# A change to a kernel

A Trainium2 kernel in Tile for eight cores. Each change is traced through the code before it is run; then its result is given, and at the end why.

## The inputs

From the reference program:

~~~python
D_MODEL = 1024
BATCH = 1
SEQ = 256
DEPTH = 2
GRID_W = 64
NA_HEADS = 4
NA_HEAD_DIM = 64
NA_KH = 8
NA_KW = 16
NA_QB = 16
MLA_HEADS = 4
MLA_Q_LORA = 256
MLA_KV_LORA = 128
MLA_NOPE = 64
MLA_ROPE = 32
MLA_V = 64
GQA_HEADS = 8
GQA_KV_HEADS = 2
GQA_HEAD_DIM = 64
N_BRANCHES = 3
FFN_HIDDEN = -(-8 * D_MODEL // (3 * 256)) * 256
Q_BLOCK = 128
ROPE_THETA = 10000.0
AXIAL_THETA = 10000.0
NORM_EPS = 1e-6
N_MOD = 6
kernel_name = "hybrid_na_mla_gqa_encoder"
_drawn_inputs = setup_float32
def setup_float32(seed: int = 0) -> dict:
    key = jax.random.key(0)
    ks = jax.random.split(key, 24)
    f32 = jnp.float32
    def w(k, shape, fan_in):
        return jax.random.normal(k, shape, f32) * fan_in ** -0.5
    def gain(k, shape):
        return 1.0 + 0.02 * jax.random.normal(k, shape, f32)
    L, D = DEPTH, D_MODEL
    return {
        "x": jax.random.normal(ks[0], (BATCH, SEQ, D), f32),
        "c": jax.random.normal(ks[1], (BATCH, D), f32),
        "ada_w": w(ks[2], (L, D, N_MOD * D), D),
        "ada_b": 0.02 * jax.random.normal(ks[3], (L, N_MOD * D), f32),
        "norm_mix_g": gain(ks[4], (L, D)),
        "norm_ffn_g": gain(ks[5], (L, D)),
        "w_in": w(ks[6], (L, D, _in_cols()), D),
        "na_rpb": 0.1 * jax.random.normal(ks[7], (L, NA_HEADS, 2 * NA_KH - 1, 2 * NA_KW - 1), f32),
        "mla_q_norm_g": gain(ks[8], (L, MLA_Q_LORA)),
        "mla_kv_norm_g": gain(ks[9], (L, MLA_KV_LORA)),
        "mla_w_uq": w(ks[10], (L, MLA_Q_LORA, MLA_HEADS * (MLA_NOPE + MLA_ROPE)), MLA_Q_LORA),
        "mla_w_ukv": w(ks[11], (L, MLA_KV_LORA, MLA_HEADS * (MLA_NOPE + MLA_V)), MLA_KV_LORA),
        "gqa_q_norm_g": gain(ks[12], (L, GQA_HEAD_DIM)),
        "gqa_k_norm_g": gain(ks[13], (L, GQA_HEAD_DIM)),
        "w_br_na": w(ks[14], (L, NA_HEADS * NA_HEAD_DIM, D), NA_HEADS * NA_HEAD_DIM),
        "w_br_mla": w(ks[15], (L, MLA_HEADS * MLA_V, D), MLA_HEADS * MLA_V),
        "w_br_gqa": w(ks[16], (L, GQA_HEADS * GQA_HEAD_DIM, D), GQA_HEADS * GQA_HEAD_DIM),
        "w_out": w(ks[17], (L, D, D), D),
        "ffn_w_gate_up": w(ks[18], (L, D, 2 * FFN_HIDDEN), D),
        "ffn_w_down": w(ks[19], (L, FFN_HIDDEN, D), FFN_HIDDEN),
        "final_norm_g": gain(ks[20], (D,)),
    }
def setup_float32(seed=0):
    import zlib
    import numpy as np
    out = dict(_drawn_inputs(seed))
    spreads = {}
    factors = {'norm_mix_g': 6.47,
     'norm_ffn_g': 3.02,
     'na_rpb': 4.574,
     'mla_q_norm_g': 8.0,
     'mla_kv_norm_g': 8.0,
     'gqa_q_norm_g': 8.0,
     'gqa_k_norm_g': 8.0,
     'final_norm_g': 2.969}
    for name, (base, spread) in spreads.items():
        noise = np.random.default_rng([zlib.crc32(name.encode()), seed]).standard_normal(out[name].shape)
        drawn = base * np.exp(spread * noise) if base else spread * noise
        out[name] = __import__('jax').numpy.asarray(drawn.astype(out[name].dtype))
    for name, factor in factors.items():
        out[name] = (out[name] * factor).astype(out[name].dtype)
    return out
def setup_inputs():
    return {k: jnp.asarray(v).astype(jnp.bfloat16) for k, v in setup_float32(0).items()}
~~~

## The kernel

This version passes the check below. Parts that the changes do not touch are left out, as marked.

~~~python
import numpy as np
import ml_dtypes
from concourse import mybir
import concourse.bass as bass
BF = mybir.dt.bfloat16
F16 = mybir.dt.float16
F32 = mybir.dt.float32
ACT = mybir.ActivationFunctionType
ALU = mybir.AluOpType
AX = mybir.AxisListType
ALL8 = ("core_a", "core_b", "hbm")
L, S, D = 2, 256, 1024
FH = 352
EPS = 1e-6
C_QN, C_QG, C_CQ, C_CKV, C_KR, C_KG, C_KN, C_VG, C_VN = 0, 64, 192, 448, 576, 608, 672, 736, 800
WCOLS = 864
XS = 1.0 / 16
def input_shard_spec():
    return {
        "c": (None, ALL8),
        "ada_w": (None, ALL8, None),
        "w_br_na": (None, None, ALL8),
        "w_br_mla": (None, None, ALL8),
        "w_br_gqa": (None, None, ALL8),
        "w_out": (None, None, ALL8),
        "ffn_w_down": (None, None, ALL8),
    }
def _tables():
# ... lines 29 to 33 left out
    def group(pos):
        ang = (pos[:, None].astype(np.float32) * inv[None, :].astype(np.float32)).astype(np.float64)
        c, s = np.cos(ang), np.sin(ang)
        return np.concatenate([c, c], 1), np.concatenate([-s, s], 1)
    ct, st = group(pos_t)
# ... lines 39 to 59 left out
    m = np.tile(vflip, (2, 4)).astype(np.float32)
# ... lines 61 to 69 left out
def kernel(tc, ins, outs):
    nc = tc.nc
    ins = {k: v if isinstance(v, bass.AP) else v[:] for k, v in ins.items()}
    pe, dve, act, pool_e, sp = nc.tensor, nc.vector, nc.scalar, nc.gpsimd, nc.sync
# ... lines 74 to 79 left out
    with contextlib.ExitStack() as es:
        cp = es.enter_context(tc.sbuf_pool(name="cp", bufs=1))
        wk = es.enter_context(tc.sbuf_pool(name="wk", bufs=1))
        pp = es.enter_context(tc.psum_pool(name="pp", bufs=1))
        ET = mybir.EngineType
        es.enter_context(tc.manual_schedule(engines={ET.Activation, ET.PE, ET.DVE, ET.Pool, ET.SP}))
        def bank(i, shape, dt=F32, name="bk"):
            return pp.tile(shape, dt, name=name, tag=f"b{i}")
        def dma(out, in_, eng=None):
            in_ = in_ if isinstance(in_, bass.AP) else in_[:]
            (eng or sp).dma_start(out=out, in_=in_)
        def tables(name):
            act.preload_act_table_set(name)
        SILU, LNEXP = "silu_and_others", "natural_log_exp_and_others"
        xn = cp.tile([128, 2, D], BF, name="xn")
# ... lines 95 to 97 left out
        HC = (118, 117, 117)
# ... lines 99 to 103 left out
        ccol = cp.tile([128, 1], BF, name="ccol")
        dma(ccol[:], ins["c"].rearrange("o d -> d o"))
        ij = cp.tile([128, 2, 128], BF, name="ij")
        dma(ij[:], ij_d[:])
        adap = []
        def load_ada(l, q):
            adap.append(cp.tile([128, 2048], BF, name=f"ada{l}{q}", tag="adap", bufs=5))
            n = 1024 if l + q == 0 else 512
            for o in range(0, 2048, n):
                dma(adap[-1][:, o:o + n], ins["ada_w"][l][:, 2048 * q + o:2048 * q + o + n])
        load_ada(0, 0)
        vec = cp.tile([128, 2, 128], BF, name="vec")
# ... lines 116 to 132 left out
        gr = cp.tile([1, 2, L, 64], BF, name="gr")
# ... lines 134 to 137 left out
        ones = cp.tile([128, 512], BF, name="ones")
        dve.memset(ones[:], 1.0)
        ones32 = cp.tile([128, 128], F32, name="ones32")
        dve.memset(ones32[:], 1.0)
        epst = cp.tile([128, 2], F32, name="epst")
        dve.memset(epst[:, 0:1], EPS)
        dve.memset(epst[:, 1:2], EPS * XS * XS)
        def warm(n):
            ps = bank(7, [128, 512])
            for _ in range(n):
                pe.matmul(ps[:], lhsT=ones[:, 0:128], rhs=ones[:], start=True, stop=True)
# ... lines 149 to 154 left out
        def load_attn(l, qs):
            W = ins["w_in"][l].rearrange("(k p) f -> p k f", p=128)
            if wq[l] is None:
                wq[l] = cp.tile([128, 8, WCOLS], BF, name=f"wq{l}")
            w = wq[l]
            t2 = ins["w_in"][l][:, 1696:1952].rearrange("(k p) (t f) -> p k t f", p=128, t=2)
            for q in qs:
                ks = slice(4 * q, 4 * q + 4)
                for s in range(2):
                    k2 = slice(4 * q + 2 * s, 4 * q + 2 * s + 2)
                    dma(w[:, k2, C_CQ:C_CQ + 416], W[:, k2, 768:1184])
                dma(w[:, ks, C_KG:C_KG + 64], t2[:, ks, 0, bass.ds(hk * 64, 64)])
                dma(w[:, ks, C_KN:C_KN + 64], W[:, ks, bass.ds(h * 64 + 256, 64)])
                dma(w[:, ks, C_QN:C_QN + 64], W[:, ks, bass.ds(h * 64, 64)])
                for s in range(1 + l):
                    k2 = slice(4 * q + 2 * s, 4 * q + 2 * s + 4 // (1 + l))
                    dma(w[:, k2, C_QG:C_QG + 128], W[:, k2, bass.ds(h * 128 + 1184, 128)])
        def load_v(l):
            W = ins["w_in"][l].rearrange("(k p) f -> p k f", p=128)
            t2 = ins["w_in"][l][:, 1696:1952].rearrange("(k p) (t f) -> p k t f", p=128, t=2)
            w = wq[l]
            for q in range(1 + l):
                ks = slice(4 * q, 4 * q + 4) if l else slice(0, 8)
                dma(w[:, ks, C_VG:C_VG + 64], t2[:, ks, 1, bass.ds(hk * 64, 64)])
                dma(w[:, ks, C_VN:C_VN + 64], W[:, ks, bass.ds(h * 64 + 512, 64)])
        def load_small(l):
            wukv[l] = cp.tile([128, 128], BF, name=f"wukv{l}")
            dma(wukv[l][:], ins["mla_w_ukv"][l][:, bass.ds(h * 128, 128)])
            wuq[l] = cp.tile([128, 2, 96], BF, name=f"wuq{l}")
            dma(wuq[l][:], ins["mla_w_uq"][l].rearrange("(k p) f -> p k f", p=128)[:, :, bass.ds(h * 96, 96)])
            rb[l] = cp.tile([128, 4, 64], BF, name=f"rb{l}")
            rp = ins["na_rpb"]
            for i in range(2):
                src = bass.AP(rp.tensor, l * 1860 + (5 - i) * 31 - 48,
                              [[465, 4], [62, 2], [1, 64], [31, 4], [1, 64]])
                dma(rb[l][64 * i:64 * i + 64],
                    src[bass.ds(h, 1), bass.ds(hh, 1)].rearrange("a b p r c -> (a b p) r c"))
        def load_gate(l):
            wgt[l] = cp.tile([128, 8, 3, 128], BF, name=f"wgt{l}", tag="wgt")
            W = ins["w_in"][l].rearrange("(k p) f -> p k f", p=128)
            for b in range(3):
                for q in range(2):
                    ks = slice(4 * q, 4 * q + 4)
                    dma(wgt[l][:, ks, b], W[:, ks, bass.ds(spid * 128 + (1952 + 1024 * b), 128)])
        def load_out(l):
            wbn[l] = cp.tile([128, 4, 128], BF, name=f"wbn{l}")
            dma(wbn[l][0:64], ins["w_br_na"][l].rearrange("(h p) f -> p h f", p=64))
            dma(wbn[l][64:128], ins["w_br_mla"][l].rearrange("(h p) f -> p h f", p=64))
            wbg[l] = cp.tile([128, 4, 128], BF, name=f"wbg{l}")
            wg_ = ins["w_br_gqa"][l].rearrange("(h p) f -> p h f", p=128)
            for q in range(2):
                dma(wbg[l][:, 2 * q:2 * q + 2], wg_[:, 2 * q:2 * q + 2])
            wo[l] = cp.tile([128, 8, 128], BF, name=f"wo{l}")
            w_ = ins["w_out"][l].rearrange("(k p) f -> p k f", p=128)
            for q in range(4):
                dma(wo[l][:, 2 * q:2 * q + 2], w_[:, 2 * q:2 * q + 2])
        def load_gu(l, qs):
            if wgu[l] is None:
                wgu[l] = cp.tile([128, 8, 2, FH], BF, name=f"wgu{l}", tag="wgu")
            W = ins["ffn_w_gate_up"][l].rearrange("(k p) f -> p k f", p=128)
            for gq in qs:
                g, q = gq // 4, gq % 4
                ks = slice(2 * q, 2 * q + 2)
                dma(wgu[l][:, ks, g], W[:, ks, bass.ds(spid * FH + 2816 * g, FH)])
        def load_down(l):
            wdn[l] = cp.tile([128, 8, 3, 128], BF, name=f"wdn{l}", tag="big3")
            wd = ins["ffn_w_down"][l].rearrange("(r q) f -> r q f", r=8)
            for q in range(4):
                rs_ = slice(2 * q, 2 * q + 2)
                dma(wdn[l][0:117, rs_].rearrange("p r c f -> p r (c f)"),
                    wd[rs_, 0:351].rearrange("r (n c) f -> n r (c f)", c=3))
            dma(wdn[l][117:118, :, 0], wd[:, 351:352].rearrange("r n f -> n r f"))
        load_attn(0, range(2))
        nat = cp.tile([128, 2, 320], F32, name="nat")
        for q in range(2):
            dma(nat[:, q], nat_d[bass.ds(half, 1)].rearrange("o p t c -> (o p) t c")[:, q])
        xo = cp.tile([128, 2, 128], BF, name="xo")
        dma(xo[:], ins["x"][0].rearrange("(t p) d -> p t d", p=128)[:, :, bass.ds(spid * 128, 128)])
        load_small(0)
        trt = cp.tile([128, 128], F32, name="trt")
        dma(trt[64:128, :], tr_d[bass.ds(half, 1)].rearrange("o p c -> (o p) c"))
        mask = cp.tile([128, 2, 64], BF, name="mask")
# ... lines 237 to 241 left out
        def pair(nm, shape, dt=F16):
            return [cp.tile(shape, dt, name=f"{nm}{l}") for l in range(L)]
        XW = 264
        mod0a = cp.tile([128, 8, 16], F32, name="mod0a")
        mod0b = cp.tile([128, 8, 32], F32, name="mod0b")
        mod1a = cp.tile([128, 8, 16], F32, name="mod1a")
        mod1b = cp.tile([128, 8, 32], F32, name="mod1b")
        both = lambda nm, shape: [cp.tile(shape, F16, name=nm)] * L
# ... lines 250 to 253 left out
        h1 = [cp.tile([128, 8, (XW, 256)[u]], F16, name=f"h1{u}") for u in range(2)]
        sall = [cp.tile([8, 256], F32, name=f"sall{i}") for i in range(3)]
        stok = cp.tile([128, 8, 2], F32, name="stok")
        fin = cp.tile([128, 8, 2, 128], F16, name="fin")
        shared = [mod0a, mod0b, mod1a, mod1b, oall[0], mall[0], xall[0]] + [a[0] for a in aall] + h1 + sall + [stok, fin]
        NS = 23
# ... lines 260 to 262 left out
        def gather(dst, src, pat="R p f -> S p R f"):
            s = cc.sems[next(sem_i)]
            inc = cc.remote_dma_broadcast_einops(dst, src, remote_sem=s, repeat=pat)
            cc.wait_inc(s, inc, acquire=[dst])
        def bc(ap_, shape):
            return ap_.broadcast_to(shape)
        def stt(out, in0, scalar, in1, op0, op1, eng=None, **kw):
            (eng or dve).scalar_tensor_tensor(out, in0, scalar, in1, op0, op1, **kw)
        flat = lambda a: a.rearrange("p a b -> p (a b)")
        sc = cp.tile([128, 4], F32, name="sc")
# ... lines 273 to 277 left out
        cs = cp.tile([128, 2], BF, name="cs")
        dve.tensor_copy(cs[:, 0:1], sc[:, 3:4])
        dve.tensor_tensor(cs[:, 1:2], sc[:, 3:4], cs[:, 0:1], ALU.subtract)
        ident, jblk = ij[:, 0], ij[:, 1]
        id32 = cp.tile([128, 128], F32, name="id32")
        dve.tensor_copy(id32[:], ident)
        ssx = cp.tile([128, 2], F32, name="ssx")
        junk = [wk.tile([128, D], BF, name="junk", tag=("P", "PT")[t]) for t in range(2)]
# ... lines 286 to 288 left out
        for j in range(8):
            for t in range(2):
                pe.transpose(xT[j // 4][:, j % 4, 128 * t:128 * t + 128], xn[:, t, 128 * j:128 * j + 128], ident)
        def mod_mm(ws, b, js=None, ps=None):
            n = 16 * len(ws)
            if ps is None:
                ps = bank(b, [128, n, 2])
            for j in js or range(n):
                pe.matmul(ps[:, j], lhsT=ws[j // 16][:, 128 * (j % 16):128 * (j % 16) + 128], rhs=cs[:],
                          start=True, stop=True)
            return ps
        def mod_send(ps, n, dst):
            m = wk.tile([128, n], F32, name=f"mp{n}")
            dve.tensor_reduce(out=m[:], in_=ps[:], axis=AX.X, op=ALU.add)
            gather(dst[:], m[:])
        mods = pair("mods", [128, 48], F32)
        def mod_sum(src, l, o, n):
            r_ = wk.tile([128, n], F32, name=f"mr{n}")
            dve.tensor_reduce(out=r_[:], in_=src[:].rearrange("p r f -> p f r"), axis=AX.X, op=ALU.add)
            b0 = rows["ada_b"] + 48 * l + o
            dve.tensor_tensor(mods[l][:, o:o + n], r_[:], vt[:, b0:b0 + n], ALU.add)
        ps_m = mod_mm(adap[0:1], 3)
        mod_send(ps_m, 16, mod0a)
        dg32 = cp.tile([128, 2, 128], F32, name="dg32")
# ... lines 313 to 316 left out
        lnx = wk.tile([128, 256], F32, name="lnr")
        act.activation(lnx[:], ps_s[:], ACT.Ln, bias=epst[:, 0:1], scale=1.0 / D)
        R0 = wk.tile([128, 256], F32, name="Rf", tag="Rf")
# ... lines 320 to 323 left out
        vt = cp.tile([128, 256], F32, name="vt")
        dve.tensor_copy(vt[:], flat(vps[:]))
        id16 = cp.tile([128, 128], F16, name="id16")
# ... lines 327 to 329 left out
        def prep_gain(l):
            grow[l] = cp.tile([1, 2, 320], BF, name=f"grow{l}")
# ... lines 332 to 345 left out
        A0 = cp.tile([128, 8], F32, name="A0")
        stt(A0[:], mods[0][:, 8:16], 1.0, vt[:, rows["mix"]:rows["mix"] + 8], ALU.add, ALU.mult)
        h0 = [cp.tile([128, 8, 256], F16, name=f"h0{u}") for u in range(2)]
        hf = cp.tile([128, 8, 256], F32, name="hf", tag="big3")
# ... lines 350 to 359 left out
        def own_cols_a():
            Aown[1][0] = cp.tile([128, 1], F32, name="Aown10")
            g0 = rows["mix"] + 8
            t_ = wk.tile([128, 8], F32, name="aown")
            stt(t_[:], mods[1][:, 8:16], 1.0, vt[:, g0:g0 + 8], ALU.add, ALU.mult)
            dve.tensor_scalar(Aown[1][0][:], t_[:, bass.ds(dpid, 1)], XS, None, ALU.mult)
        def own_cols(l, i):
            b = 24 * i
            if i == 1:
                Aown[l][i] = cp.tile([128, 1], F32, name=f"Aown{l}{i}")
                g0 = rows[("mix", "ffn")[i]] + 8 * l
                t_ = wk.tile([128, 8], F32, name="aown")
                stt(t_[:], mods[l][:, b + 8:b + 16], 1.0, vt[:, g0:g0 + 8], ALU.add, ALU.mult)
                dve.tensor_scalar(Aown[l][i][:], t_[:, bass.ds(dpid, 1)], XS, None, ALU.mult)
            gown[l][i] = cp.tile([128, 1], F32, name=f"gown{l}{i}")
            dve.tensor_scalar(gown[l][i][:], mods[l][:, b + 16:b + 24][:, bass.ds(dpid, 1)],
                              0.5 if i == 0 else 1.0, None, ALU.mult)
        btok = cp.tile([128, WCOLS], F32, name="btok")
        bb = cp.tile([128, 8, 128], F16, name="bb")
        def attn_bias_rows():
            dve.tensor_copy(bb[:], bc(mods[1][:, 0:8].unsqueeze(2), [128, 8, 128]))
            dve.tensor_scalar(h1[0][:, :, 256:257], mods[1][:, 0:8].unsqueeze(2), 0.5, None, ALU.mult)
        def ffn_bias(l):
            dve.tensor_copy(xall[l][:, :, 256:257], mods[l][:, 24:32].unsqueeze(2))
        def attn_bias_tok(a, n, b):
            ps = bank(b, [128, n])
            def mm(ks):
                for k in ks:
                    pe.matmul(ps[:], lhsT=bb[:, k], rhs=wq[1][:, k, a:a + n], start=k == 0, stop=k == 7)
            return mm, lambda: dve.tensor_copy(btok[:, a:a + n], ps[:])
        cosg, sing, wuqg, wukvg, rbm = ([None] * L for _ in range(5))
        def prep_tab(l, b):
            tabs = []
            for q in range(2):
                ps = bank(b + q, [128, 320])
                pe.matmul(ps[:], lhsT=ones[0:1, 0:128], rhs=grow[l][:, q], start=True, stop=True)
                t_ = cp.tile([128, 320], F32, name=f"tab{l}{q}")
                dve.tensor_tensor(t_[:], ps[:], nat[:, q], ALU.mult)
                tabs.append(t_)
            cosg[l], sing[l] = tabs
        def prep_w(l):
            wukvg[l] = cp.tile([128, 128], F32, name=f"wukvg{l}")
            r = rows["mkv"] + l
            pool_e.tensor_scalar(wukvg[l][:], wukv[l][:], vt[:, r:r + 1], None, ALU.mult)
            wuqg[l] = cp.tile([128, 2, 128], F32, name=f"wuqg{l}")
            sc_ = 96.0 ** -0.5
            for k in range(2):
                g = vt[:, rows["mq"] + 2 * l + k:rows["mq"] + 2 * l + k + 1]
                pool_e.tensor_scalar(wuqg[l][:, k, 0:96], wuq[l][:, k], g, sc_, ALU.mult, ALU.mult)
                for p_ in range(2):
                    pool_e.tensor_copy(wuqg[l][:, k, 96 + 16 * p_:112 + 16 * p_],
                                       wuqg[l][:, k, 80 - 16 * p_:96 - 16 * p_])
        def prep_mask(l):
            rbm[l] = cp.tile([128, 256], BF, name=f"rbm{l}")
            t_ = wk.tile([128, 256], BF, name="rbt")
            mk = lambda i: bc(mask[:, i].unsqueeze(1), [128, 4, 64])
            t3 = t_[:].rearrange("p (r c) -> p r c", r=4)
            pool_e.tensor_tensor(t3, rb[l][:], mk(0), ALU.mult)
            pool_e.tensor_tensor(rbm[l][:].rearrange("p (r c) -> p r c", r=4), t3, mk(1), ALU.add)
        def rstd_tile(sa, b):
            ps = bank(b, [128, 256])
            pe.matmul(ps[:], lhsT=ones32[0:8, :], rhs=sa[:], start=True, stop=True)
            l_ = wk.tile([128, 256], F32, name="lnr")
            act.activation(l_[:], ps[:], ACT.Ln, bias=epst[:, 1:2], scale=XS * XS / D)
            r_ = wk.tile([128, 256], F32, name="Rf", tag="Rf")
            act.activation(r_[:], l_[:], ACT.Exp, scale=-0.5)
            return r_
        def rstd_tok(sa, own, b):
            ps = bank(b, [128, 2])
            for t in range(2):
                pe.matmul(ps[:, t:t + 1], lhsT=sa[:, 128 * t:128 * t + 128], rhs=ones32[0:8, 0:1], start=True, stop=True)
            l_ = wk.tile([128, 2], F32, name="lnt")
            act.activation(l_[:], ps[:, 0:2], ACT.Ln, bias=epst[:, 1:2], scale=XS * XS / D)
            r_ = wk.tile([128, 3], F32, name="rtok")
            act.activation(r_[:, 0:2], l_[:], ACT.Exp, scale=-0.5)
            if own:
                dve.tensor_copy(r_[:, 2:3], r_[:, bass.ds(dhalf, 1)])
            return r_
        xres = cp.tile([128, 256], F32, name="xres")
        def attention(l, H, sa):
# ... lines 440 to 451 left out
            R = None
# ... lines 453 to 460 left out
            def lo_mm(i, ks=range(8)):
                for k in ks:
                    a, b = lo[i]
                    pe.matmul(out[i][:, a:b], lhsT=lhs(1, k, i), rhs=w[:, k, cols[i].start + a:cols[i].start + b],
                              start=False, stop=k == 7)
# ... lines 466 to 468 left out
            lo_mm(1)
            def ev(out, in_, r, col):
                n = in_.shape[-1]
                if l > 0:
                    stt(out, in_, rt[:, r:r + 1], btok[:, col:col + n], ALU.mult, ALU.add)
                else:
                    dve.tensor_copy(out, in_)
            def evs(out, in_, r):
                if l > 0:
                    act.activation(out, in_, ACT.Copy, scale=rt[:, r:r + 1])
                else:
                    act.copy(out, in_)
            T = wk.tile([128, 320], F32, name="T", tag="T")
            ckv = wk.tile([128, 2, 128], F32, name="ckv", tag="ckv")
            K2 = wk.tile([128, 2, 128], F32, name="K2", tag="K2")
            KG = wk.tile([128, 2, 128], F32, name="KG", tag="KG")
            cq = wk.tile([128, 256], F32, name="cq", tag="cq")
            qn = wk.tile([128, 64], F32, name="qn")
            vv = wk.tile([128, 2, 128], F16, name="vv")
            st = wk.tile([128, 8], F32, name="st")
            rs = wk.tile([128, 8], F32, name="rs")
            rs2 = wk.tile([128, 4], F32, name="rs2")
            lnst = wk.tile([128, 8], F32, name="lnst")
            j1 = wk.tile([128, 256], F32, name="j1")
            j2 = wk.tile([128, 64], F32, name="j2")
            ra = wk.tile([128, 320], F32, name="ra", tag="ra")
            rbb = wk.tile([128, 320], F32, name="rbb", tag="rbb")
            v4 = lambda x, a, b: x[:, a:b].rearrange("p (g a b) -> p g a b", a=2, b=16)
            def rope_sin(a, b):
                for q in range(2):
                    pool_e.tensor_tensor(v4(rbb, a, b)[:, :, q], v4(T, a, b)[:, :, 1 - q], v4(sing[l], a, b)[:, :, q],
                                         ALU.mult)
            dve.memset(rs[:, 4:5], 1.0)
            ktmp = wk.tile([128, 2, 64], F32, name="ktmp")
# ... lines 503 to 526 left out
            def k_transposes(t):
                pe.transpose(p_t[:, t], ckv[:, t], id32[:])
                pe.transpose(p_k2[:, t], K2[:, t], id32[:])
                pe.transpose(p_kg[:, t], KG[:, t], id32[:])
            lo_mm(2, range(6))
            k_transposes(0)
            lo_mm(2, range(6, 8))
            k_transposes(1)
            ckvT = wk.tile([128, 256], F32, name="ckvT")
            act.copy(ckvT[:], flat(p_t[:]))
            ev(T[:, 192:320], po[:, 64:192], 2, C_QG)
            rope_sin(192, 320)
            ev(cq[:], po[:, 192:448], 2, C_CQ)
            ev(qn[:], po[:, 0:64], 2, C_QN)
            p_k = bank(2, [64, 256])
            pe.matmul(p_k[:], lhsT=wukvg[l][:, 0:64], rhs=ckvT[:], start=True, stop=True)
            act.activation(j1[:], cq[:], ACT.Square, scale=1.0 / 16, accum_out=st[:, 5:6])
            p_cq = bank(3, [128, 3, 128])
            for i in range(2):
                pe.transpose(p_cq[:, i], cq[:, 128 * i:128 * i + 128], id32[:])
            pe.transpose(p_cq[0:64, 2], qn[:], id32[:])
            dve.tensor_tensor(ra[:, 192:320], T[:, 192:320], cosg[l][:, 192:320], ALU.mult)
            knT = wk.tile([64, 256], F32, name="knT", tag="knT")
            dve.tensor_copy(knT[:], flat(p_k2[0:64]))
            qr = wk.tile([128, 128], F32, name="qr")
            dve.tensor_tensor(qr[:], ra[:, 192:320], rbb[:, 192:320], ALU.add)
            for i in range(2):
                qg = T[:, 192 + 64 * i:256 + 64 * i]
                stt(j2[:], qg, 1.0 / 64, qg, ALU.mult, ALU.mult, accum_out=st[:, 6 + i:7 + i])
            cqT = wk.tile([128, 2, 128], F32, name="cqT")
            kfT = wk.tile([128, 256], F32, name="kfT", tag="kfT")
            kgT = wk.tile([128, 256], F32, name="kgT", tag="kgT")
            qfT = wk.tile([128, 128], F32, name="qfT")
            qnT = wk.tile([64, 128], F32, name="qnT")
            qgT = wk.tile([128, 128], F32, name="qgT")
            act.mul(qnT[:], p_cq[0:64, 2], 0.125)
            act.copy(cqT[:], p_cq[:, 0:2])
            act.copy(kfT[64:128], flat(p_k2[64:128]))
            act.copy(kgT[:], flat(p_kg[:]))
            act.activation(lnst[:, 5:8], st[:, 5:8], ACT.Ln, bias=epst[:, 0:1])
            act.activation(rs[:, 5:8], lnst[:, 5:8], ACT.Exp, scale=-0.5)
            p_q2 = bank(5, [128, 128])
            pe.transpose(p_q2[:], qr[:], id32[:])
            p_s = [bank(b_, [128, 256]) for b_ in (7, 0, 3, 1)]
            pe.matmul(p_s[0][:], lhsT=jblk, rhs=rbm[l][:], start=True, stop=False)
            pe.matmul(p_s[0][:], lhsT=qnT[:], rhs=knT[:], start=False, stop=True)
            dve.tensor_copy(qgT[:], p_q2[:])
            dve.tensor_copy(kfT[0:64], p_k[:])
            P = wk.tile([128, 4, 256], F16, name="P", tag="P")
            sums = wk.tile([128, 4], F32, name="sums")
            mx = wk.tile([128, 4], F32, name="mx")
            nb = wk.tile([128, 4], F32, name="nb")
            rsu = wk.tile([128, 4], F32, name="rsu")
            PT = wk.tile([128, 4, 2, 128], F16, name="PT", tag="PT")
            vm = wk.tile([128, 2, 64], F16, name="vm")
            p_pt = [bank(b_, [128, 2, 2, 128], F16) for b_ in (2, 3, 6)]
            def smax(i):
                dve.tensor_reduce(out=mx[:, i:i + 1], in_=p_s[i][:], axis=AX.X, op=ALU.max)
                stt(nb[:, i:i + 1], mx[:, i:i + 1], -1.0, rs[:, 4 + i:5 + i], ALU.mult, ALU.mult)
                act.activation(P[:, i], p_s[i][:], ACT.Exp, bias=nb[:, i:i + 1], scale=rs[:, 4 + i:5 + i],
                               accum_out=sums[:, i:i + 1])
            smax(0)
            p_q = bank(4, [128, 128])
            for i in range(2):
                pe.matmul(p_q[:], lhsT=wuqg[l][:, i], rhs=cqT[:, i], start=i == 0, stop=i == 1)
            dve.tensor_tensor(qfT[64:128], p_q[64:128], trt[64:128], ALU.mult)
            act.copy(qfT[0:64], p_q[0:64])
            for i in range(2):
                pe.matmul(p_s[2 + i][:], lhsT=qgT[64 * i:64 * i + 64], rhs=kgT[64 * i:64 * i + 64], start=True, stop=True)
            pe.matmul(p_s[1][:], lhsT=qfT[:], rhs=kfT[:], start=True, stop=True)
            pv = bank(4, [128, 3, 128])
            for t in range(2):
                for k in range(8):
                    pe.matmul(pv[:, t], lhsT=H[0][:, k, chunk[t]], rhs=w[:, k, 736:864], start=k == 0, stop=k == 7)
            for t in range(2):
                pe.matmul(pv[:, 2, 64 * t:64 * t + 64], lhsT=ckvT[:, 128 * t:128 * t + 128], rhs=wukvg[l][:, 64:128],
                          start=True, stop=True)
            GW = 257 if l else 256
            pgs = [bank(b_, [128, GW]) for b_ in (7, 6, 4)]
            mws = adap[1:3] if l == 0 else adap[4:6]
            ps_b = mod_mm(mws, 5, range(16))
            def gate_mm(b, ks=range(8)):
                for k in ks:
                    pe.matmul(pgs[b][:], lhsT=wgt[l][:, k, b], rhs=H[0][:, k, 0:GW], start=k == 0, stop=k == 7)
            def snorm(i):
                dve.reciprocal(rsu[:, i:i + 1], sums[:, i:i + 1])
                dve.tensor_scalar(P[:, i], P[:, i], rsu[:, i:i + 1], None, ALU.mult)
                for t in range(2):
                    pe.transpose(ppt[i][:, t], P[:, i, 128 * t:128 * t + 128], id16[:])
            ppt = {0: p_pt[0][:, 0], 2: p_pt[0][:, 1], 3: p_pt[1][:, 0], 1: p_pt[2][:, 0]}
            smax(2)
            smax(3)
            smax(1)
            act.copy(flat(vm[:]), pv[:, 2])
            if l == 0:
                for t in range(2):
                    act.copy(vv[:, t], pv[:, t])
            snorm(0)
            snorm(2)
            mod_mm(mws, 5, range(16, 32), ps_b)
            snorm(3)
            gate_mm(0, range(2))
            snorm(1)
            if l > 0:
                for t in range(2):
                    ev(vv[:, t], pv[:, t], t, C_VG)
            act.copy(PT[:, 0], ppt[0])
            act.copy(PT[:, 2], ppt[2])
            act.copy(PT[:, 3], ppt[3])
            dve.tensor_copy(PT[:, 1], ppt[1])
            if l > 0:
                R = rstd_tile(sa, 1)
            p_o = bank(0, [128, 2, 128])
            V = [lambda t: vv[:, t, 64:128], lambda t: vm[:, t], lambda t: vv[:, t, 0:64], lambda t: vv[:, t, 0:64]]
            for i in (0, 2, 3, 1):
                for t in range(2):
                    pe.matmul(p_o[64 * (i % 2):64 * (i % 2) + 64, i // 2], lhsT=V[i](t), rhs=PT[:, i, t],
                              start=t == 0, stop=t == 1)
            oT = wk.tile([128, 2, 128], F16, name="oT")
            dve.tensor_copy(oT[:], p_o[:])
            gather(oall[l][:].rearrange("p r a b -> p r (a b)"), flat(oT[:]))
            gate_mm(0, range(2, 8))
            if l == 0:
                hold(oT[0:1, 0, 0:1])
                load_gu(0, range(6))
            tables(SILU)
            mod_send(ps_b, 32, (mod0b, mod1b)[l])
            gate_mm(1)
            gate_mm(2)
            gb = wk.tile([128, 3], F32, name="gb")
            out = []
            for b in range(3):
                t_ = wk.tile([128, 256], F32, name=f"gate{b}")
                if l > 0:
                    g_ = wk.tile([128, 256], F32, name="graw", bufs=2)
# ... lines 662 to 668 left out
        def pre_scale(a, l, i):
            xA = wk.tile([128, 256], F32, name="xA")
            gA = wk.tile([128, 1], F32, name="gA")
            dve.tensor_scalar(xA[:], xres[:], a, None, ALU.mult)
            dve.tensor_scalar(gA[:], gown[l][i][:], a, None, ALU.mult)
            return lambda out, ps: stt(out, ps, gA[:, 0:1], xA[:], ALU.mult, ALU.add)
        def add_res(l, i, ps):
            stt(xres[:], ps, gown[l][i][:, 0:1], xres[:], ALU.mult, ALU.add)
        def squares():
            sq = wk.tile([128, 256], F32, name="sq")
            act.activation(sq[:], xres[:], ACT.Square)
            ps = bank(6, [1, 256])
            pe.matmul(ps[:], lhsT=ones32[:, 0:1], rhs=sq[:], start=True, stop=True)
            row = wk.tile([1, 256], F32, name="ssrow", bufs=2)
            act.copy(row[:], ps[:])
            return row
        load_out(0)
        load_small(1)
        load_ada(1, 0)
        holds = cp.tile([1, 8], F16, name="holds")
        holdf = cp.tile([1, 1], F32, name="holdf")
        def hold32(t):
            dma(holdf[:], t)
        hold_i = iter(range(8))
        def hold(t):
            i = next(hold_i)
            dma(holds[:, i:i + 1], t)
        H, sa = h0, None
        for l in range(L):
            gt = attention(l, H, sa)
            if l == 0:
                prep_gain(1)
                gfin = cp.tile([128, 1], F32, name="gfin")
                f0 = rows["fin"]
                dve.tensor_scalar(gfin[:], vt[:, f0:f0 + 8][:, bass.ds(dpid, 1)], XS, None, ALU.mult)
            O = oall[l]
# ... lines 705 to 711 left out
            for b, p_ in enumerate((p_n, p_m, p_g)):
                m_ = wk.tile([128, 256], F32, name=f"mg{b}", tag=("ckv", "K2", "cq")[b])
                stt(m_[:], gt[b][:], 1.0, p_[:], ALU.add, ALU.mult)
                ms.append(m_)
                if b == 1:
                    m01 = wk.tile([128, 256], F32, name="m01", tag="KG")
                    dve.tensor_tensor(m01[:], ms[0][:], ms[1][:], ALU.add)
            mg = wk.tile([128, 256], F16, name="mg")
# ... lines 720 to 742 left out
            xa = wk.tile([128, 256], F16, name="xa")
            scaled(xa[:], p_y[:])
            gather(xall[l][:, :, 0:256], xa[:])
            add_res(l, 0, p_y[:])
            warm(3)
            row = squares()
            gather(sall[2 * l][:], row[:], "R p f -> S (R p) f")
            if l == 0:
                hold32(row[:, 0:1])
                load_attn(1, range(2))
# ... lines 753 to 759 left out
            X = xall[l]
            R = None
            bk = ((0, 1), (2, 5), (0, 1))
            p_d = bank(3, [128, 256])
            for c in range(3):
                n = HC[c]
                pg, pu = bank(bk[c][0], [128, 257]), bank(bk[c][1], [128, 257])
                bgu = wk.tile([128, 2], F32, name="bgu", bufs=3)
                for p_, g in ((pg, 0), (pu, 1)):
                    for k in range(8):
                        pe.matmul(p_[0:n], lhsT=wgu[l][:, k, g, c::3], rhs=X[:, k, 0:257], start=k == 0, stop=k == 7)
                    if R is None:
                        R = rstd_tile(sall[2 * l], 4)
                        tables(SILU)
                tg = wk.tile([128, 256], F32, name="tg", tag=("kfT", "knT", "kgT")[c])
                dve.tensor_copy(bgu[0:n, 0:1], pg[0:n, 256:257])
                dve.tensor_tensor(tg[0:n], pg[0:n, 0:256], R[0:n], ALU.mult)
                sl = wk.tile([128, 256], F32, name="sl", bufs=2)
                act.activation(sl[0:n], tg[0:n], ACT.Silu, bias=bgu[0:n, 0:1])
                tu = wk.tile([128, 256], F32, name="tu", tag=("T", "ra", "rbb")[c])
                dve.tensor_copy(bgu[0:n, 1:2], pu[0:n, 256:257])
                dve.tensor_tensor(tu[0:n], pu[0:n, 0:256], R[0:n], ALU.mult)
                a_ = wk.tile([128, 256], F16, name=f"act{c}")
# ... lines 783 to 785 left out
            if l == 0:
                hold(a_[0:1, 0:1])
                load_v(1)
                m2, e2 = attn_bias_tok(0, 448, 1)
                m2(range(3))
                prep_w(1)
                prep_mask(1)
            def down(c):
                n = HC[c]
                for r in range(8):
                    pe.matmul(p_d[:], lhsT=wdn[l][0:n, r, c], rhs=aall[c][l][0:n, r],
                              start=c == 0 and r == 0, stop=c == 2 and r == 7)
            down(0)
            down(1)
            if l == 0:
                warm(1)
            else:
                warm(3)
            scaled = pre_scale(Aown[1][0][:, 0:1] if l == 0 else gfin[:, 0:1], l, 1)
            down(2)
            if l == 0:
                xs = wk.tile([128, 2, 256], F16, name="xs")
# ... lines 808 to 819 left out
                m2(range(3, 8))
                row = squares()
                gather(h1[1][:], xs[:, 1])
                gather(sall[1][:], row[:], "R p f -> S (R p) f")
                m1, e1 = attn_bias_tok(448, 416, 0)
                m1(range(8))
                e2()
                e1()
                H, sa = h1, sall[1]
        add_res(1, 1, p_d[:])
        sq = wk.tile([128, 256], F32, name="sq")
        act.activation(sq[:], xres[:], ACT.Square)
        xg = wk.tile([128, 256], F16, name="xg")
        scaled(xg[:], p_d[:])
# ... lines 834 to 836 left out
        sst = wk.tile([128, 2], F32, name="sst")
# ... lines 838 to 842 left out
        yf = wk.tile([128, 256], F16, name="yf")
        dve.tensor_copy(yf[:], flat(p_f[:]))
        gather(fin[:].rearrange("p r t f -> p r (t f)"), yf[:])
        ssum = wk.tile([128, 2], F32, name="ssum")
        dve.tensor_reduce(out=ssum[:], in_=stok[:].rearrange("p r t -> p t r"), axis=AX.X, op=ALU.add)
        rt = wk.tile([128, 2], F32, name="rtf")
        act.activation(ssum[:], ssum[:], ACT.Ln, bias=epst[:, 1:2], scale=XS * XS / D)
        act.activation(rt[:], ssum[:], ACT.Exp, scale=-0.5)
        for t in range(2):
            ob = wk.tile([128, 8, 128], BF, name=f"ob{t}", tag=("P", "PT")[t])
            dve.tensor_scalar(ob[:], fin[:, :, t], rt[:, t:t + 1], None, ALU.mult)
            dma(outs[0][0][128 * t:128 * t + 128, :], ob[:].rearrange("p r f -> p (r f)"), sp if t == 0 else act)
~~~

## The check

Each version is built for the chip and then run in the instruction-level simulator with its race detector on. The run must end, and the outputs must be finite and agree with the reference within bounds. A version can fail by a data race, a semaphore race, a deadlock, NaN or inf, wrong values, a read of memory that it has not written, or a refusal by the build. The simulator fills memory that was never written with NaN and refuses most reads of bytes that still belong to an earlier tile. Tile gives a tile its slot at its first write; tiles of one tag take their slots in the order in which the code first writes them, while other ready work may be reordered; a deadlock over slots is found when the kernel is built.

## Change 1, to the kernel above

~~~diff
--- before.py
+++ after.py
@@ -232,6 +232,7 @@
         dma(xo[:], ins["x"][0].rearrange("(t p) d -> p t d", p=128)[:, :, bass.ds(spid * 128, 128)])
         load_small(0)
         trt = cp.tile([128, 128], F32, name="trt")
+        dve.memset(trt[0:64, :], 1.0)
         dma(trt[64:128, :], tr_d[bass.ds(half, 1)].rearrange("o p c -> (o p) c"))
         mask = cp.tile([128, 2, 64], BF, name="mask")
         dma(mask[:], mask_d[:, :, 0:64])
@@ -416,14 +417,18 @@
             t3 = t_[:].rearrange("p (r c) -> p r c", r=4)
             pool_e.tensor_tensor(t3, rb[l][:], mk(0), ALU.mult)
             pool_e.tensor_tensor(rbm[l][:].rearrange("p (r c) -> p r c", r=4), t3, mk(1), ALU.add)
-        def rstd_tile(sa, b):
+        def rstd_mm(sa, b):
             ps = bank(b, [128, 256])
             pe.matmul(ps[:], lhsT=ones32[0:8, :], rhs=sa[:], start=True, stop=True)
+            return ps
+        def rstd_act(ps):
             l_ = wk.tile([128, 256], F32, name="lnr")
             act.activation(l_[:], ps[:], ACT.Ln, bias=epst[:, 1:2], scale=XS * XS / D)
             r_ = wk.tile([128, 256], F32, name="Rf", tag="Rf")
             act.activation(r_[:], l_[:], ACT.Exp, scale=-0.5)
             return r_
+        def rstd_tile(sa, b):
+            return rstd_act(rstd_mm(sa, b))
         def rstd_tok(sa, own, b):
             ps = bank(b, [128, 2])
             for t in range(2):
@@ -532,22 +537,26 @@
             k_transposes(0)
             lo_mm(2, range(6, 8))
             k_transposes(1)
+            mws = adap[1:3] if l == 0 else adap[4:6]
+            ps_b = None
+            p_s0 = bank(7, [128, 256])
+            pe.matmul(p_s0[:], lhsT=jblk, rhs=rbm[l][:], start=True, stop=False)
+            if l > 0:
+                ps_b = mod_mm(mws, 5, range(12))
             ckvT = wk.tile([128, 256], F32, name="ckvT")
             act.copy(ckvT[:], flat(p_t[:]))
             ev(T[:, 192:320], po[:, 64:192], 2, C_QG)
             rope_sin(192, 320)
+            ev(qn[:], po[:, 0:64], 2, C_QN)
             ev(cq[:], po[:, 192:448], 2, C_CQ)
-            ev(qn[:], po[:, 0:64], 2, C_QN)
-            p_k = bank(2, [64, 256])
-            pe.matmul(p_k[:], lhsT=wukvg[l][:, 0:64], rhs=ckvT[:], start=True, stop=True)
-            act.activation(j1[:], cq[:], ACT.Square, scale=1.0 / 16, accum_out=st[:, 5:6])
             p_cq = bank(3, [128, 3, 128])
+            pe.transpose(p_cq[0:64, 2], qn[:], id32[:])
             for i in range(2):
                 pe.transpose(p_cq[:, i], cq[:, 128 * i:128 * i + 128], id32[:])
-            pe.transpose(p_cq[0:64, 2], qn[:], id32[:])
-            dve.tensor_tensor(ra[:, 192:320], T[:, 192:320], cosg[l][:, 192:320], ALU.mult)
             knT = wk.tile([64, 256], F32, name="knT", tag="knT")
             dve.tensor_copy(knT[:], flat(p_k2[0:64]))
+            act.activation(j1[:], cq[:], ACT.Square, scale=1.0 / 16, accum_out=st[:, 5:6])
+            dve.tensor_tensor(ra[:, 192:320], T[:, 192:320], cosg[l][:, 192:320], ALU.mult)
             qr = wk.tile([128, 128], F32, name="qr")
             dve.tensor_tensor(qr[:], ra[:, 192:320], rbb[:, 192:320], ALU.add)
             for i in range(2):
@@ -561,17 +570,16 @@
             qgT = wk.tile([128, 128], F32, name="qgT")
             act.mul(qnT[:], p_cq[0:64, 2], 0.125)
             act.copy(cqT[:], p_cq[:, 0:2])
+            act.copy(kgT[:], flat(p_kg[:]))
+            pe.matmul(p_s0[:], lhsT=qnT[:], rhs=knT[:], start=False, stop=True)
+            p_q2 = bank(6 if False else 0, [128, 128])
+            pe.transpose(p_q2[:], qr[:], id32[:])
+            act.copy(qgT[:], p_q2[:])
+            p_k = bank(2, [64, 256])
+            pe.matmul(p_k[:], lhsT=wukvg[l][:, 0:64], rhs=ckvT[:], start=True, stop=True)
             act.copy(kfT[64:128], flat(p_k2[64:128]))
-            act.copy(kgT[:], flat(p_kg[:]))
-            act.activation(lnst[:, 5:8], st[:, 5:8], ACT.Ln, bias=epst[:, 0:1])
-            act.activation(rs[:, 5:8], lnst[:, 5:8], ACT.Exp, scale=-0.5)
-            p_q2 = bank(5, [128, 128])
-            pe.transpose(p_q2[:], qr[:], id32[:])
-            p_s = [bank(b_, [128, 256]) for b_ in (7, 0, 3, 1)]
-            pe.matmul(p_s[0][:], lhsT=jblk, rhs=rbm[l][:], start=True, stop=False)
-            pe.matmul(p_s[0][:], lhsT=qnT[:], rhs=knT[:], start=False, stop=True)
-            dve.tensor_copy(qgT[:], p_q2[:])
-            dve.tensor_copy(kfT[0:64], p_k[:])
+            p_sg = bank(3, [128, 2, 256])
+            p_s = [p_s0[:], None, p_sg[:, 0], p_sg[:, 1]]
             P = wk.tile([128, 4, 256], F16, name="P", tag="P")
             sums = wk.tile([128, 4], F32, name="sums")
             mx = wk.tile([128, 4], F32, name="mx")
@@ -579,21 +587,28 @@
             rsu = wk.tile([128, 4], F32, name="rsu")
             PT = wk.tile([128, 4, 2, 128], F16, name="PT", tag="PT")
             vm = wk.tile([128, 2, 64], F16, name="vm")
-            p_pt = [bank(b_, [128, 2, 2, 128], F16) for b_ in (2, 3, 6)]
             def smax(i):
-                dve.tensor_reduce(out=mx[:, i:i + 1], in_=p_s[i][:], axis=AX.X, op=ALU.max)
+                dve.tensor_reduce(out=mx[:, i:i + 1], in_=p_s[i], axis=AX.X, op=ALU.max)
                 stt(nb[:, i:i + 1], mx[:, i:i + 1], -1.0, rs[:, 4 + i:5 + i], ALU.mult, ALU.mult)
-                act.activation(P[:, i], p_s[i][:], ACT.Exp, bias=nb[:, i:i + 1], scale=rs[:, 4 + i:5 + i],
+                act.activation(P[:, i], p_s[i], ACT.Exp, bias=nb[:, i:i + 1], scale=rs[:, 4 + i:5 + i],
                                accum_out=sums[:, i:i + 1])
             smax(0)
+            act.activation(lnst[:, 5:8], st[:, 5:8], ACT.Ln, bias=epst[:, 0:1])
+            act.activation(rs[:, 5:8], lnst[:, 5:8], ACT.Exp, scale=-0.5)
+            for i in range(2):
+                pe.matmul(p_s[2 + i], lhsT=qgT[64 * i:64 * i + 64], rhs=kgT[64 * i:64 * i + 64], start=True, stop=True)
             p_q = bank(4, [128, 128])
             for i in range(2):
                 pe.matmul(p_q[:], lhsT=wuqg[l][:, i], rhs=cqT[:, i], start=i == 0, stop=i == 1)
-            dve.tensor_tensor(qfT[64:128], p_q[64:128], trt[64:128], ALU.mult)
-            act.copy(qfT[0:64], p_q[0:64])
-            for i in range(2):
-                pe.matmul(p_s[2 + i][:], lhsT=qgT[64 * i:64 * i + 64], rhs=kgT[64 * i:64 * i + 64], start=True, stop=True)
-            pe.matmul(p_s[1][:], lhsT=qfT[:], rhs=kfT[:], start=True, stop=True)
+            dve.tensor_copy(kfT[0:64], p_k[:])
+            smax(2)
+            dve.tensor_tensor(qfT[:], p_q[:], trt[:], ALU.mult)
+            if l > 0:
+                ps_r = rstd_mm(sa, 1)
+            smax(3)
+            p_s1 = bank(0, [128, 256])
+            p_s[1] = p_s1[:]
+            pe.matmul(p_s1[:], lhsT=qfT[:], rhs=kfT[:], start=True, stop=True)
             pv = bank(4, [128, 3, 128])
             for t in range(2):
                 for k in range(8):
@@ -603,39 +618,40 @@
                           start=True, stop=True)
             GW = 257 if l else 256
             pgs = [bank(b_, [128, GW]) for b_ in (7, 6, 4)]
-            mws = adap[1:3] if l == 0 else adap[4:6]
-            ps_b = mod_mm(mws, 5, range(16))
             def gate_mm(b, ks=range(8)):
                 for k in ks:
                     pe.matmul(pgs[b][:], lhsT=wgt[l][:, k, b], rhs=H[0][:, k, 0:GW], start=k == 0, stop=k == 7)
+            p_pt = [bank(b_, [128, 2, 2, 128], F16) for b_ in (2, 3, 6)]
+            ppt = {0: p_pt[0][:, 0], 2: p_pt[0][:, 1], 3: p_pt[1][:, 0], 1: p_pt[2][:, 0]}
+            def srec(i):
+                dve.reciprocal(rsu[:, i:i + 1], sums[:, i:i + 1])
             def snorm(i):
-                dve.reciprocal(rsu[:, i:i + 1], sums[:, i:i + 1])
                 dve.tensor_scalar(P[:, i], P[:, i], rsu[:, i:i + 1], None, ALU.mult)
                 for t in range(2):
                     pe.transpose(ppt[i][:, t], P[:, i, 128 * t:128 * t + 128], id16[:])
-            ppt = {0: p_pt[0][:, 0], 2: p_pt[0][:, 1], 3: p_pt[1][:, 0], 1: p_pt[2][:, 0]}
-            smax(2)
-            smax(3)
+            def vev(t):
+                if l == 0:
+                    act.copy(vv[:, t], pv[:, t])
+                else:
+                    ev(vv[:, t], pv[:, t], t, C_VG)
+            srec(0)
+            snorm(0)
             smax(1)
             act.copy(flat(vm[:]), pv[:, 2])
-            if l == 0:
-                for t in range(2):
-                    act.copy(vv[:, t], pv[:, t])
-            snorm(0)
+            srec(2)
+            srec(3)
             snorm(2)
-            mod_mm(mws, 5, range(16, 32), ps_b)
             snorm(3)
-            gate_mm(0, range(2))
+            srec(1)
+            vev(0)
             snorm(1)
-            if l > 0:
-                for t in range(2):
-                    ev(vv[:, t], pv[:, t], t, C_VG)
+            vev(1)
+            if ps_b is None:
+                ps_b = mod_mm(mws, 5, range(12))
             act.copy(PT[:, 0], ppt[0])
             act.copy(PT[:, 2], ppt[2])
             act.copy(PT[:, 3], ppt[3])
             dve.tensor_copy(PT[:, 1], ppt[1])
-            if l > 0:
-                R = rstd_tile(sa, 1)
             p_o = bank(0, [128, 2, 128])
             V = [lambda t: vv[:, t, 64:128], lambda t: vm[:, t], lambda t: vv[:, t, 0:64], lambda t: vv[:, t, 0:64]]
             for i in (0, 2, 3, 1):
@@ -645,12 +661,15 @@
             oT = wk.tile([128, 2, 128], F16, name="oT")
             dve.tensor_copy(oT[:], p_o[:])
             gather(oall[l][:].rearrange("p r a b -> p r (a b)"), flat(oT[:]))
-            gate_mm(0, range(2, 8))
+            mod_mm(mws, 5, range(12, 32), ps_b)
+            mod_send(ps_b, 32, (mod0b, mod1b)[l])
+            gate_mm(0)
+            if l > 0:
+                R = rstd_act(ps_r)
             if l == 0:
                 hold(oT[0:1, 0, 0:1])
                 load_gu(0, range(6))
             tables(SILU)
-            mod_send(ps_b, 32, (mod0b, mod1b)[l])
             gate_mm(1)
             gate_mm(2)
             gb = wk.tile([128, 3], F32, name="gb")
@@ -686,9 +705,6 @@
         load_small(1)
         load_ada(1, 0)
         holds = cp.tile([1, 8], F16, name="holds")
-        holdf = cp.tile([1, 1], F32, name="holdf")
-        def hold32(t):
-            dma(holdf[:], t)
         hold_i = iter(range(8))
         def hold(t):
             i = next(hold_i)
@@ -743,13 +759,14 @@
             xa = wk.tile([128, 256], F16, name="xa")
             scaled(xa[:], p_y[:])
             gather(xall[l][:, :, 0:256], xa[:])
+            if l == 0:
+                hold(xa[0:1, 0:1])
+                load_attn(1, range(2))
             add_res(l, 0, p_y[:])
             warm(3)
             row = squares()
             gather(sall[2 * l][:], row[:], "R p f -> S (R p) f")
             if l == 0:
-                hold32(row[:, 0:1])
-                load_attn(1, range(2))
                 prep_tab(1, 4)
                 mod_sum(mod1a, 1, 0, 16)
                 own_cols_a()
@@ -786,8 +803,8 @@
             if l == 0:
                 hold(a_[0:1, 0:1])
                 load_v(1)
-                m2, e2 = attn_bias_tok(0, 448, 1)
-                m2(range(3))
+                m2, e2 = attn_bias_tok(0, 448, 2)
+                m2(range(5))
                 prep_w(1)
                 prep_mask(1)
             def down(c):
@@ -798,7 +815,7 @@
             down(0)
             down(1)
             if l == 0:
-                warm(1)
+                m2(range(5, 7))
             else:
                 warm(3)
             scaled = pre_scale(Aown[1][0][:, 0:1] if l == 0 else gfin[:, 0:1], l, 1)
@@ -817,14 +834,17 @@
                 load_out(1)
                 load_gu(1, range(8))
                 load_down(1)
-                m2(range(3, 8))
+                m2(range(7, 8))
+                m1, e1 = attn_bias_tok(448, 288, 0)
+                m1(range(8))
                 row = squares()
                 gather(h1[1][:], xs[:, 1])
                 gather(sall[1][:], row[:], "R p f -> S (R p) f")
-                m1, e1 = attn_bias_tok(448, 416, 0)
-                m1(range(8))
+                m3, e3 = attn_bias_tok(736, 128, 1)
+                m3(range(8))
                 e2()
                 e1()
+                e3()
                 H, sa = h1, sall[1]
         add_res(1, 1, p_d[:])
         sq = wk.tile([128, 256], F32, name="sq")
@@ -848,7 +868,9 @@
         rt = wk.tile([128, 2], F32, name="rtf")
         act.activation(ssum[:], ssum[:], ACT.Ln, bias=epst[:, 1:2], scale=XS * XS / D)
         act.activation(rt[:], ssum[:], ACT.Exp, scale=-0.5)
-        for t in range(2):
-            ob = wk.tile([128, 8, 128], BF, name=f"ob{t}", tag=("P", "PT")[t])
-            dve.tensor_scalar(ob[:], fin[:, :, t], rt[:, t:t + 1], None, ALU.mult)
-            dma(outs[0][0][128 * t:128 * t + 128, :], ob[:].rearrange("p r f -> p (r f)"), sp if t == 0 else act)
+        obs = [wk.tile([128, 8, 128], BF, name=f"ob{t}", tag=("P", "PT")[t]) for t in range(2)]
+        for t, c in ((0, 0), (0, 4), (1, 0)):
+            n = 8 if t else 4
+            dve.tensor_scalar(obs[t][:, c:c + n], fin[:, c:c + n, t], rt[:, t:t + 1], None, ALU.mult)
+            dma(outs[0][0][128 * t:128 * t + 128, 128 * c:128 * (c + n)],
+                obs[t][:, c:c + n].rearrange("p r f -> p (r f)"), act if t else sp)
~~~

### Trace

1. Hunks, in order.
- `trt[0:64]` memset to 1.0 on the vector engine.
- `rstd_tile` split into `rstd_mm` (PSUM) and `rstd_act`.
- Attention: `p_s0` (bank 7) opened early; for `l > 0`, `mod_mm` chunks 0 to 11 in bank 5 early; `qn` before `cq`.
- `p_q2` moves from bank 5 to 0, and `p_k` (bank 2) goes later; the scores of heads 2 and 3 move from banks 3 and 1 into one tile, `p_sg = bank(3, [128, 2, 256])`.
- `smax` order becomes 0, 2, 3, 1; `p_s1` in bank 0; `ps_r` in bank 1; `qfT` in one multiply.
- `srec`, `snorm`, `vev` reordered; `p_pt` created later.
- `mod_send` before the gates; `rstd_act(ps_r)` before `tables(SILU)`.
- `hold32` dropped; `hold(xa[0:1, 0:1])` and `load_attn(1)` earlier.
- Bias rows: banks 2, 0, 1 with columns 448 + 288 + 128.
- Output written in three pieces.

2. `trt`. The DMA fills `trt[64:128]`, the memset fills `trt[0:64]`, so all 128 rows exist before `dve.tensor_tensor(qfT[:], p_q[:], trt[:], ALU.mult)`. One input is PSUM and one SBUF, which is legal. Rows 0 to 63 are multiplied by 1.0, equal to the old copy. Closed.

3. Early `p_s0`. The group opens with `start=True, stop=False` and closes at `start=False, stop=True`. Do the matmuls between clear its bits? They write banks 5 (layer 1) and 3. A `first_mm` clears only its own bank, so the partial sum survives. `rbm[l]` is produced before: no printed line between the new and old places calls `prep_mask`. Closed.

4. Early bank claims. PE claims bank 7, bank 5 (layer 1) and then bank 0 while `p_k2` and `p_kg` still have readers. `act.copy(kfT[64:128], flat(p_k2[64:128]))` follows `act.copy(qgT[:], p_q2[:])`, so a `p_k2` in bank 0 would close a cycle. The lines that give `p_t`, `p_k2`, `p_kg` and `out` their banks are left out; nothing is concluded from them.

5. `p_q2`, `p_s1`, `p_o` in bank 0. `qgT` is read out on ACT before `p_s1` is written; `smax(1)` reads `p_s1` before `p_o`'s first write. None of those readers depends on a later PE instruction. Closed.

6. `p_sg`. Size: 2 × 256 × 4 = 2048 bytes, exactly one bank. The writers are
`pe.matmul(p_s[2 + i], lhsT=qgT[64 * i:64 * i + 64], rhs=kgT[64 * i:64 * i + 64], start=True, stop=True)`.
Trip i=0: contraction over partitions 0 to 63, output columns 0 to 255 of bank 3, output partitions 0 to 127. Trip i=1: contraction over partitions 64 to 127, output columns 256 to 511 of bank 3, the same 128 output partitions.
First question: does the second `first_mm` spoil the first result? It clears bits, not data, and nothing accumulates afterwards, so values are unaffected by that rule.
Second question: are the two writes ordered in time? The operands start at partitions 0 and 64, so the matmuls occupy different row tiles, which the array runs concurrently. The Trainium skill, on PSUM, says different row tiles cannot access one bank at once, that software must synchronise them, and that two such writes into one bank × quadrant raise the collision error. PE queue order gives starts and ends in order but does not keep the two streams apart. Tile gives two TensorE instructions only queue order and excepts precisely this case, requiring each row tile to have its own PSUM tile.
Between the two trips there is no other instruction and no wait. Both operands, `qgT` and `kgT`, are complete before the first. Before the change the outputs were banks 3 and 1, which kept the row tiles in separate banks. The suspicion stays open as a fault: an unordered pair of PSUM writes in bank 3, in both layers.

7. Readers of `p_sg`. `smax(3)` reduces half 1 on the vector engine while ACT may be in the Exp on half 0. These are different engines in one tile and bank, and Tile serialises such pairs. Closed. This does not help step 6, where both accesses are TensorE.

8. Other two-row-tile candidates. `p_o` writes partitions `64 * (i % 2)` with a contraction of 128, which makes column tiles on disjoint partitions, not row tiles. `p_s0` accumulates with K=128 and then K=64 as one data-dependent group: the second matmul needs `qnT`, produced after PE's `qn` transpose, which follows the first matmul. No match with step 6.

9. `smax` scale. `smax(0)` uses `rs[:, 4:5]`, set by memset. `smax(2)` and `smax(3)` use `rs[:, 6:8]`, written by the Exp emitted just before them. Closed.

10. `ps_r` in bank 1. It is written after the `kgT` and `kfT` copies and read by `rstd_act`; no printed tile takes bank 1 between. The Ln and Exp precede `tables(SILU)`. Closed.

11. Transposed probabilities. `p_pt[1]` takes bank 3 at `snorm(3)`, after `smax(2)` and `smax(3)`. `p_pt[2]` writes bank 6 at `snorm(1)`, before `gate_mm(1)`, so first-write order is sound although `pgs` is created earlier. Closed.

12. `mod_mm`. Indices 0 to 11 and 12 to 31 cover all 32, each a complete one-matmul group; `mod_send` follows the last. The count of printed gathers is unchanged. Closed.

13. Holds. `xa` is F16, matching `holds`. Printed holds are three, with eight places; some lines that could call it are left out.

14. Bias rows. `m2` covers k 0 to 4, 5 to 6, then 7, with `start` at 0 and `stop` at 7. Bank 2's previous printed tile, `pg` of c=1, has been read. Columns 0–448, 448–736 and 736–864 cover `btok`; `load_v(1)` precedes the last range. Closed.

15. Output. `(0,0)` and `(0,4)` write four blocks each, `(1,0)` writes eight: disjoint and complete.

16. Weighing. The finding of step 6 lies entirely in printed lines and occurs in layer 0 on every schedule, since the two matmuls are adjacent. The slot question of step 4 rests on unseen banks and ranks below. The forecast is a PSUM bank conflict between the row tiles of heads 2 and 3 in bank 3.

Verdict before the run: it fails with a data race (chance of passing: 21 in 100).

### Result

The version failed with a data race.

~~~text
concourse.bass_interp.WorkerRaceCondition: Worker process crashed during simulation: 1 (exit code 1), 2 (exit code 1), 3 (exit code 1), 4 (exit code 1), 5 (exit code 1), 6 (exit code 1), 7 (exit code 1), 8 (exit code 1)
Worker 1 raised bass_rust.PsumBankConflict: PSUM bank conflict (core 0): PE WRITE(bk_539) and the earlier PE WRITE(bk_539) both use PSUM bank 3, partitions 0-31, and nothing orders them: the earlier instruction is PE instruction #222 and engine PE is only synchronized with PE instructions through #220. PSUM collision: two Tensor Engine matmuls from different row tiles (stationary operands at SBUF partitions 0 and 64, tiling mode 64x128) write the same PSUM bank quadrant (partitions 0-127 and 0-127) without ordering. The PE array runs different row tiles of one tiling mode concurrently; on trn2 [cut]
Prior Instruction I-552 :  PE Matmult wait:S[Activation_88]>=27 out=[dt.float32@bk_539_set:[[512, 128], [1, 256]]] in=[dt.float32@kgT_525_set:[[256, 64], [1, 256]], dt.float32@qgT_528_set:[[128, 64], [1, 128]]] start_tensor_calc=True stop_tensor_calc=True tile_size=(64, 128) tile_position=(0, 0)  layer=timed_kernel
Current Instruction I-553 :  PE Matmult out=[dt.float32@bk_539_set+256:[[512, 128], [1, 256]]] in=[dt.float32@kgT_525_set+16384:[[256, 64], [1, 256]], dt.float32@qgT_528_set+8192:[[128, 64], [1, 128]]] start_tensor_calc=True stop_tensor_calc=True tile_size=(64, 128) tile_position=(64, 0)  update:S[PE_88]+=2 layer=timed_kernel
Prior Instruction Traceback:
File "kernel.py", line 714, in kernel
gt = attention(l, H, sa)
File "kernel.py", line 599, in attention
pe.matmul(p_s[2 + i], lhsT=qgT[64 * i:64 * i + 64], rhs=kgT[64 * i:64 * i + 64], start=True, stop=True)
~~~

## Trying a fix

Step 6 already found this: I-552 and I-553, tile positions (0, 0) and (64, 0), write the halves of `p_sg` in bank 3 with no order between them. The repair must give heads 2 and 3 separate banks; bank 1 held head 3 before, so `ps_r` must follow there.

~~~diff
--- before.py
+++ after.py
@@ -579,6 +579,6 @@
             pe.matmul(p_k[:], lhsT=wukvg[l][:, 0:64], rhs=ckvT[:], start=True, stop=True)
             act.copy(kfT[64:128], flat(p_k2[64:128]))
-            p_sg = bank(3, [128, 2, 256])
-            p_s = [p_s0[:], None, p_sg[:, 0], p_sg[:, 1]]
+            p_sg = [bank(b_, [128, 256]) for b_ in (3, 1)]
+            p_s = [p_s0[:], None, p_sg[0][:], p_sg[1][:]]
             P = wk.tile([128, 4, 256], F16, name="P", tag="P")
             sums = wk.tile([128, 4], F32, name="sums")
@@ -604,6 +604,4 @@
             smax(2)
             dve.tensor_tensor(qfT[:], p_q[:], trt[:], ALU.mult)
-            if l > 0:
-                ps_r = rstd_mm(sa, 1)
             smax(3)
             p_s1 = bank(0, [128, 256])
@@ -617,4 +615,6 @@
                 pe.matmul(pv[:, 2, 64 * t:64 * t + 64], lhsT=ckvT[:, 128 * t:128 * t + 128], rhs=wukvg[l][:, 64:128],
                           start=True, stop=True)
+            if l > 0:
+                ps_r = rstd_mm(sa, 1)
             GW = 257 if l else 256
             pgs = [bank(b_, [128, GW]) for b_ in (7, 6, 4)]
~~~

The two row tiles now write banks 3 and 1, as before the change. In layer 1 `ps_r` takes bank 1 only after `smax(3)` has read it, and no reader in `smax(3)` needs a later PE instruction, so no cycle arises. No tag and no PSUM bank is added. The remaining risk is a second fault in left-out lines, such as the early claims of banks 7, 5 and 0; it weighs moderately. Chance of passing: 77 in 100.

The patched version passed the check.

The run confirms that separate banks for heads 2 and 3 clear the conflict and that the later `ps_r` brings no deadlock; it was not run on a chip. The patch cures the fault. Separate banks were not the only repair, although the try says that the repair must give them: a real wait between the two matmuls would also order them. The patch gives up the shared tile and the early `rstd_mm(sa, 1)`, which now follows the `pv` matmuls in layer 1. That place for `ps_r` was not tested against an earlier one, such as directly after `smax(3)`.

## Why change 1 failed

The rule is on the Trainium skill's PSUM page: different row tiles may not access one bank at once, and software must keep them apart. Program order on PE does not. Banks 3 and 1 kept the two score matmuls apart in the first kernel, although they were adjacent there too.

A chip would be harmed too: the skill reports this case measured, with error 1004 at four or more fp32 columns per matmul, and here there are 256.

The trace in hindsight. The forecast was right, and by the real cause. Step 6 decided it.

One item of step 1 is false: the `smax` order does not become 0, 2, 3, 1, since the first kernel already calls `smax(0)`, `smax(2)`, `smax(3)` and `smax(1)` in that order; only their places move. Nothing in the forecast rests on it. Step 8 holds on `p_s0`: both stationary operands start at partition 0, and the second matmul waits for `qnT`, which the scalar engine reads from a PE transpose issued after the first matmul.

Steps 4 and 10 left bank claims partly on omitted lines. The patched version keeps the early claims of banks 7, 5 and 0 and builds, so the deadlock doubt of step 4 is settled there. It moves `ps_r`, so its run does not test the place that step 10 judged.

To carry over. When outputs of several matmuls are put into one PSUM bank, check the start partitions of each matmul's operands: two matmuls from different row tiles of one tiling mode into one bank and quadrant need separate banks, or a wait or an explicit drain between them, even at disjoint columns.
